# A change to a kernel

A Trainium2 kernel in raw Bass for eight cores. Each change is traced through the code before it is run; then its result is given, and at the end why.

## The inputs

From the reference program:

~~~python
D_MODEL = 1024
BATCH = 1
SEQ = 1024
DEPTH = 1
DEC_BATCH = 1
DEC_SEQ = 64
PAST_LEN = 1024
CHUNK = 64
HEAD_DIM = 64
N_HEADS = (D_MODEL // 2) // HEAD_DIM
ATT_DIM = N_HEADS * HEAD_DIM
CONV_DIM = D_MODEL // 2
CONV_W = 3
MIX_DIM = ATT_DIM + CONV_DIM
IN_DIM = 4 * ATT_DIM + N_HEADS + 4 * CONV_DIM
SPLIT_POINTS = (ATT_DIM, 2 * ATT_DIM, 3 * ATT_DIM, 4 * ATT_DIM, 4 * ATT_DIM + N_HEADS,
                4 * ATT_DIM + N_HEADS + CONV_DIM, 4 * ATT_DIM + N_HEADS + 2 * CONV_DIM,
                4 * ATT_DIM + N_HEADS + 3 * CONV_DIM)
Q_BLOCK = 128
ATTN_SCALE = HEAD_DIM ** -0.5
EPS = 1e-6
NEG = -1e30
kernel_name = "fox_shortconv_parallel_hybrid_step"
_drawn_inputs = setup_inputs
def setup_inputs(seed: int = 0) -> dict:
    key = jax.random.key(seed)
    ks = jax.random.split(key, 16)
    f32 = jnp.float32
    x_prompt = jax.random.normal(ks[0], (BATCH, SEQ, D_MODEL), f32)
    x_sample = jax.random.normal(ks[1], (DEC_BATCH, DEC_SEQ, D_MODEL), f32)
    cache_k = jax.random.normal(ks[2], (DEPTH, DEC_BATCH, PAST_LEN, N_HEADS, HEAD_DIM), f32)
    cache_v = jax.random.normal(ks[3], (DEPTH, DEC_BATCH, PAST_LEN, N_HEADS, HEAD_DIM), f32)
    cache_logf = jax.nn.log_sigmoid(3.0 + jax.random.normal(ks[4], (DEPTH, DEC_BATCH, PAST_LEN, N_HEADS), f32))
    state_conv = 0.5 * jax.random.normal(ks[5], (DEPTH, DEC_BATCH, CONV_W - 1, CONV_DIM), f32)
    norm_g = 1.0 + 0.01 * jax.random.normal(ks[6], (DEPTH, D_MODEL), f32)
    w_in = jax.random.normal(ks[7], (DEPTH, D_MODEL, IN_DIM), f32) * D_MODEL ** -0.5
    b_f = jax.random.uniform(ks[8], (DEPTH, N_HEADS), f32, minval=1.0, maxval=6.0)
    q_norm_g = 1.0 + 0.01 * jax.random.normal(ks[9], (DEPTH, HEAD_DIM), f32)
    k_norm_g = 1.0 + 0.01 * jax.random.normal(ks[10], (DEPTH, HEAD_DIM), f32)
    conv_w = jax.random.normal(ks[11], (DEPTH, CONV_W, CONV_DIM), f32) * CONV_W ** -0.5
    att_out_g = 1.0 + 0.01 * jax.random.normal(ks[12], (DEPTH, ATT_DIM), f32)
    conv_out_g = 1.0 + 0.01 * jax.random.normal(ks[13], (DEPTH, CONV_DIM), f32)
    w_out = jax.random.normal(ks[14], (DEPTH, MIX_DIM, D_MODEL), f32) * (0.5 * MIX_DIM ** -0.5)
    return {"x_prompt": x_prompt, "x_sample": x_sample, "cache_k": cache_k, "cache_v": cache_v,
            "cache_logf": cache_logf, "state_conv": state_conv, "norm_g": norm_g, "w_in": w_in,
            "b_f": b_f, "q_norm_g": q_norm_g, "k_norm_g": k_norm_g, "conv_w": conv_w,
            "att_out_g": att_out_g, "conv_out_g": conv_out_g, "w_out": w_out}
def setup_inputs(seed=0):
    import zlib
    import numpy as np
    out = dict(_drawn_inputs(seed))
    spreads = {}
    factors = {'cache_logf': 27.115,
     'state_conv': 9.285,
     'norm_g': 3.817,
     'q_norm_g': 8.0,
     'k_norm_g': 5.107,
     'att_out_g': 64.0,
     'conv_out_g': 64.0}
    for name, (base, spread) in spreads.items():
        noise = np.random.default_rng([zlib.crc32(name.encode()), seed]).standard_normal(out[name].shape)
        drawn = base * np.exp(spread * noise) if base else spread * noise
        out[name] = __import__('jax').numpy.asarray(drawn.astype(out[name].dtype))
    for name, factor in factors.items():
        out[name] = (out[name] * factor).astype(out[name].dtype)
    return out
~~~

## The kernel

This version passes the check below. Parts that the changes do not touch are left out, as marked.

~~~python
from contextlib import ExitStack
import concourse.bass as bass
from concourse import mybir
ALU = mybir.AluOpType
ACT = mybir.ActivationFunctionType
AX = mybir.AxisListType.X
F32 = mybir.dt.float32
F32R = mybir.dt.float32r
BF16 = mybir.dt.bfloat16
NCORES = 8
P = 128
DM = 1024
KD = DM // P
NH = 8
HD = 64
AD = NH * HD
CD = 512
CJ = CD // P
SEQ = 1024
NS = 64
QS = 10
PAST = 1024
PB = SEQ // P
OWN = PB - 1
NT = PB
NEW = PB
NB = 2 * PB + 1
EPS = 1e-6
HALO = 2
YC = P + QS
# ... lines 31 to 33 left out
KVF = 2 * AD + NH
CHUNKS = [(0, 320), (320, 640), (640, KVF)]
# ... lines 36 to 41 left out
NOUT = DM // P
OUT_ITEMS = [("z", 0), ("z", 1), ("z", 2), ("z", 3), ("a", 0), ("a", 1), ("a", 2), ("a", 3)]
SMALL = {}
for _name, _n in (("gx", KD), ("gq", 1), ("gk", 1), ("gk_row", HD), ("ga_g", CJ), ("gc_g", CJ), ("tap", CJ * 3), ("past", CJ * 2),
                  ("b_bc", NH), ("vis", NB), ("bias", NB)):
    SMALL[_name] = (sum(n for _, n in SMALL.values()), _n)
NSMALL = sum(n for _, n in SMALL.values())
TILES = list(range(PB))
# ... lines 50 to 61 stand in the diff
    with ctx:
        LIMIT = 229368
        def region(first, end=LIMIT):
            spot = [first]
            def put(name, shape, dt):
                size = 2 if dt == BF16 else 4
                for n in shape[1:]:
                    size *= n
                t = nc.alloc_sbuf_tensor_at(name, shape, dt, offset=spot[0])
                spot[0] += (size + 31) // 32 * 32
                assert spot[0] <= end, (name, spot[0], end)
                return t
            return put, spot
        put, spot = region(16512)
        squares_f = put("squares_f", [P, 2 * P], F32)
        ident, upto_f = squares_f[:, 0:P], squares_f[:, P:2 * P]
# ... lines 78 to 86 left out
        gx, gq, gk, gk_row, ga_g, gc_g, tap, past, b_bc, vis, bias = (small_f[:, c0:c0 + n] for c0, n in SMALL.values())
# ... lines 88 to 107 left out
        rden = put("rden", [P, NH + 1], F32)
        ho = put("ho", [P, KD, OC], F32)
        r_own = put("r_own", [P, OC], F32)
        own_at = spot[0]
        scratch = put("scratch", [P, KD * OC], F32)
        own_sq = scratch[:, :].rearrange("p (k n) -> p k n", k=KD)
        q_f = scratch[:, 0:CJ * YC].rearrange("p (j n) -> p j n", j=CJ)
        q_sq = scratch[:, CJ * YC:2 * CJ * YC].rearrange("p (j n) -> p j n", j=CJ)
        gates, _ = region(own_at, spot[0])
        gc = gates("gc", [P, CJ, YC], F32)
        ga = gates("ga", [P, CJ, YC], F32)
        z_at = spot[0]
        z = put("z", [P, CJ, YC], F32)
        masks_f = region(z_at, spot[0])[0]("masks_f", [P, MASKS], F32)
        z_inv = put("z_inv", [P, YC], F32)
        conv_at = spot[0]
        z_sq = put("z_sq", [P, CJ, YC], F32)
        conv, _ = region(conv_at, spot[0])
# ... lines 126 to 128 left out
        a_sq = region(conv_at, spot[0])[0]("a_sq", [P, CJ, YC], F32)
# ... lines 130 to 134 left out
        v_at = spot[0]
        v_sb = put("v_sb", [P, NT, AD], F32)
        k_fresh = region(v_at + K_NEW_IN * AD * 4, v_at + PB * AD * 4)[0]("k_fresh", [NS, AD], F32)
        keys_at = spot[0]
        k_sq = put("k_sq", [P, AD], F32)
        kn = put("kn", [P, 2, AD], F32)
        keys_end = spot[0]
# ... lines 142 to 148 stand in the diff
        put, spot = region(first)
        x_at = first + 2 * KD * KVF * 4
        w_hi = put("w_hi", [P, KD, KVF], F32R)
# ... lines 152 to 158 stand in the diff
        sel = put("sel", [P, NH, P], F32R)
        neg_ct = put("neg_ct", [P, NB * P], F32R)
        sums_at = spot[0]
        total = put("total", [P, NB, NH], F32)
        before = put("before", [P, NB, NH], F32)
# ... lines 164 to 166 left out
        sums_end = spot[0]
        pt_s = put("pt_s", [P, PB + 1, P], F32)
        prob = put("prob", [P, 2, SEQ], F32)
        pt = put("pt", [P, 2, PB, 2, P], F32)
        assert spot[0] <= x_at + KD * 2 * P * 4
# ... lines 172 to 176 left out
        assert spot[0] <= x_at + KD * 2 * P * 4
        put, spot = region(x_at + KD * 2 * P * 4)
        ckt = put("ckt", [P, CJ, PAST], F32)
        y_out = put("y_out", [P, NOUT, YC], F32)
        put, _ = region(sums_at, sums_end)
        y_sum = put("y_sum", [P, 3, YC], F32)
        ps = ctx.enter_context(nc.psum_tensor("ps", [P, 8, 512], F32))
        sem = lambda name: ctx.enter_context(nc.semaphore(name))
        consts_loaded = sem("consts_loaded")
        small_loaded = sem("small_loaded")
        x_first_loaded = [sem("x_first_loaded_0"), sem("x_first_loaded_1")]
# ... lines 188 to 194 stand in the diff
        cache_lf_loaded = sem("cache_lf_loaded")
        residual_loaded = sem("residual_loaded")
        k_stored = sem("k_stored")
        v_stored = sem("v_stored")
        lf_stored = sem("lf_stored")
# ... lines 200 to 203 left out
        dve_chain = sem("dve_chain")
# ... lines 205 to 214 left out
        w_low_made = sem("w_low_made")
# ... lines 216 to 231 left out
        own_normed = sem("own_normed")
# ... lines 233 to 244 left out
        z_normed = sem("z_normed")
        gates_made = sem("gates_made")
        z_gated = sem("z_gated")
# ... lines 248 to 259 left out
        den_inverted = sem("den_inverted")
        p_turned = sem("p_turned")
        p_taken_dve = sem("p_taken_dve")
        p_taken_act = sem("p_taken_act")
# ... lines 264 to 269 left out
        weighed = sem("weighed")
        att_put = sem("att_put")
# ... lines 272 to 290 left out
        def slot(b):
            return (b + RAW) % SLOTS
        def block(b):
            i = slot(b)
            return w_raw[:, i, 0:KD * P] if i < RAW else ring[:, i - RAW, :]
        def out_block(branch, n):
            return NOWN + OUT_ITEMS.index((branch, n // 2))
        def block_ready(b):
            return block_loaded[slot(b)], 16 * ((b + RAW) // SLOTS + (slot(b) >= RAW))
        def block_used(b):
            if b < NOWN:
                return block_made, b + 1
            branch, m = OUT_ITEMS[b - NOWN]
            return (out_z_made if branch == "z" else out_a_made), 2 * m + 2
        def own_cols(kind):
# ... lines 306 to 312 stand in the diff
        def x_raw(p):
            return (xr1 if p == 1 else xr0)[:, :].rearrange("p (k n) -> p k n", n=P)
        C_GROUPS = [(0, 4, True), (4, 8, True), (8, 12, False), (12, 16, True), (16, 17, False)]
        S_BANK = 5
        def c_taken(g):
# ... lines 318 to 320 left out
        def c_turned_at(g):
            s0, s1, _ = C_GROUPS[g]
# ... lines 323 to 326 left out
        def _(sp):
# ... lines 328 to 330 left out
                    sp.wait_ge(x_low_made, p if p > 2 else 1)
                sp.dma_start(x_raw(p), x_tiles[t]).then_inc(x_loaded[p % 2], 16)
            def load_x_part(p, k0, k1, loaded):
                sp.dma_start(x_raw(p)[:, k0:k1, :], x_tiles[TILES[p]][:, k0:k1, :]).then_inc(loaded, 16)
            def load_xt(p):
# ... lines 336 to 353 stand in the diff
                sp.dma_start(block(b), w_blocks[b]).then_inc(block_loaded[i], 16)
            sp.dma_start(small_f[:, :], small).then_inc(small_loaded, 16)
            load_w(0)
            load_x_part(0, 0, XK, x_first_loaded[0])
            load_x_part(1, 0, XK, x_first_loaded[1])
            load_w(1)
            load_x_part(0, XK, KD, x_loaded[0])
# ... lines 361 to 382 stand in the diff
                load_x(p + 1)
                load_block(3 * p)
                load_xt(p + 1)
                load_block(3 * p + 1)
# ... lines 387 to 391 left out
            for b in range(3 * LAST - 1, NOWN):
                load_block(b)
# ... lines 394 to 399 left out
            for b in range(NOWN, NOWN + 2):
                load_block(b)
            sp.wait_ge(chunk_made, 3 * NT)
            sp.dma_start(cv[:, :, :], cached_v).then_inc(cache_v_loaded, 16)
            load_block(NOWN + 2)
# ... lines 405 to 408 left out
            load_block(NOWN + 3)
# ... lines 410 to 415 left out
            for b in range(NOWN + 4, NOWN + NOUT):
                load_block(b)
            for j in range(0, NOUT, 2):
                sp.wait_ge(y_made, min(j + 2, NOUT - 1))
                if j + 2 == NOUT:
# ... lines 421 to 426 left out
            sp.wait_ge(y_stored, 16 * NOUT // 2)
        @program.scalar
        def _(act):
            def x_high(p):
                act.wait_ge(x_loaded[p % 2], 16 * (p // 2 + 1))
                if p >= 2:
                    act.wait_ge(chunk_made, 3 * (p - 1))
                k0 = XK if p < 2 else 0
                act.copy(x_view(p)[:, k0:KD, 0, :], x_raw(p)[:, k0:KD, :]).then_inc(x_high_made, 1)
            def x_first(p):
# ... lines 437 to 444 stand in the diff
                act.wait_ge(xt_loaded, 16 * (p + 1))
                act.activation(xt[:, :], xt[:, :], ACT.Square, accum_out=x_ss[:, t:t + 1]).then_inc(x_squared, 1)
                act.wait_ge(x_squared, p + 1)
                act.activation(x_rms[:, t:t + 1], x_ss[:, t:t + 1], ACT.Sqrt, scale=1.0 / DM, bias=eps_c[:, :]).then_inc(x_rooted, 1)
            def chunk_ready(p, c):
                act.wait_ge(chunk_made, chunks_made(p, c))
            def chunk_view(p, c):
                c0, c1 = CHUNKS[c]
                return ps[:, chunk_bank(p, c), 0:c1 - c0]
# ... lines 454 to 458 left out
            def square_b(p):
# ... lines 460 to 466 left out
                act.activation(v_sb[:, t, 0:V_B], bank[:, K_B:K_B + V_B], ACT.Copy, scale=x_inv[:, t:t + 1])
            def k_root(p):
# ... lines 469 to 471 left out
                act.activation(k_rms[:, t, :], k_ss[:, t, :], ACT.Sqrt, scale=1.0 / HD, bias=k_eps[:, t:t + 1]).then_inc(k_rooted, 1)
            def take_vf(p):
# ... lines 474 to 477 left out
                act.activation(v_sb[:, t, V_B:AD], bank[:, 0:V_C], ACT.Copy, scale=x_inv[:, t:t + 1])
                act.activation(fx[:, t, :], bank[:, V_C:V_C + NH], ACT.Copy, scale=x_inv[:, t:t + 1]).then_inc(vf_taken, 1)
            def kt_high(p):
# ... lines 481 to 483 left out
                if p == 0:
                    act.activation(kt_new[:, :, :], bank[:, :, 0:NS], ACT.Copy, scale=gk[:, :])
                for odd, (r, _) in enumerate(HALVES):
                    ins = act.copy(kt[r, odd:NH:2, t * P:(t + 1) * P], bank[r])
                ins.then_inc(kt_high_made, 1)
# ... lines 489 to 491 left out
            w_high(0, 0, W_FIRST)
            x_first(0)
            w_high(0, W_FIRST, KVF)
            x_first(1)
            w_high(1)
            x_high(0)
# ... lines 498 to 518 stand in the diff
            take_vf(1)
            tok(2)
            for p in range(2, LAST):
                if p > 2:
                    x_high(p + 1)
                square_a(p)
                if p == 4:
                    act.wait_ge(q_summed, 2)
                    for n in range(2):
                        act.activation(q_sq[:, 2 * n:2 * n + 2, :], ps[:, 6 + n, 0:2 * YC].rearrange("p (j n) -> p j n", n=YC), ACT.Sqrt,
                                       scale=1.0 / HD, bias=eps_c[:, :]).then_inc(q_rooted, 1)
# ... lines 530 to 538 left out
                tok(p + 1)
# ... lines 540 to 543 left out
                if p == 5:
                    act.wait_ge(q_scaled, 1)
                    for odd, (r, other) in enumerate(HALVES):
                        for to in (r, other):
                            ins = act.copy(qp_hi[to, odd:NH:2, :], q_f[r, :, 0:P])
                    ins.then_inc(q_high_made, 1)
# ... lines 550 to 560 left out
            act.activation(z_inv[:, :], ps[:, 7, 0:YC], ACT.Sqrt, scale=1.0 / CD, bias=eps_c[:, :]).then_inc(z_rooted, 1)
# ... lines 562 to 565 left out
            def take_c(g):
                s0, s1, _ = C_GROUPS[g]
# ... lines 568 to 581 left out
            def p_second(i):
                act.wait_ge(p_turned, 2 * i + 4)
                if i >= 4:
                    act.wait_ge(weighed, i // 2 - 1)
                act.copy(pt[:, i // 2 % 2, CJ:PB, i % 2, :], ps[:, 6, :].rearrange("p (b n) -> p b n", n=P)).then_inc(p_taken_act, 1)
            def att_high(j):
                act.wait_ge(att_put, j + 1)
# ... lines 589 to 592 left out
            act.activation(ga[:, :, :], ga[:, :, :], ACT.Silu).then_inc(gates_made, 1)
            act.activation(gc[:, :, :], gc[:, :, :], ACT.Silu).then_inc(gates_made, 1)
# ... lines 595 to 598 left out
            act.copy(pt_s[0:NS, NEW, :], ps[0:NS, 6, 0:P]).then_inc(p_taken_act, 1)
            soft(1)
            p_second(0)
            for i in range(2, NH):
                soft(i)
                if i == 2:
                    act.wait_ge(sample_weighed, 1)
                    act.wait_ge(sample_den_made, 1)
                    act.activation(o_s[:, :], ps[:, 2, 0:P], ACT.Copy, scale=rden[:, NH:NH + 1]).then_inc(o_taken, 1)
# ... lines 608 to 617 left out
            act.activation(a_inv[:, :], ps[:, 6, 0:YC], ACT.Sqrt, scale=1.0 / AD, bias=eps_c[:, :]).then_inc(a_rooted, 1)
        @program.gpsimd
        def _(pool):
# ... lines 621 to 626 left out
            pool.memset(head_ones[0:HD, 0:HD], 1.0).then_inc(pads_made, 1)
            pool.memset(head_ones[HD:P, HD:P], 1.0).then_inc(pads_made, 1)
            pool.wait_ge(pads_made, 7)
            pool.wait_ge(own_squared, 1)
            for n, half in enumerate((CJ, 2, 1)):
# ... lines 632 to 644 left out
            for n in range(NOUT - 1):
# ... lines 646 to 649 left out
        def _(dve):
            done = [0]
            def link(ins):
                done[0] += 1
                ins.then_inc(dve_chain, 1)
                dve.wait_ge(dve_chain, done[0])
            def x_low(p):
                dve.wait_ge(x_high_made, p + 1)
                v = x_view(p)
                ks = slice(XK if p < 2 else 0, KD)
                dve.tensor_tensor(v[:, ks, 1, :], x_raw(p)[:, ks, :], v[:, ks, 0, :].bitcast(F32), ALU.subtract).then_inc(x_low_made, 1)
            def x_first(p):
                dve.wait_ge(x_first_high, p + 1)
                v = x_view(p)
                dve.tensor_tensor(v[:, 0:XK, 1, :], x_raw(p)[:, 0:XK, :], v[:, 0:XK, 0, :].bitcast(F32), ALU.subtract).then_inc(x_first_low, 1)
# ... lines 665 to 671 stand in the diff
                dve.wait_ge(x_rooted, p + 1)
                dve.tensor_scalar(k_eps[:, t:t + 1], x_ss[:, t:t + 1], EPS / DM, EPS * EPS, ALU.mult, ALU.add)
                dve.reciprocal(x_inv[:, t:t + 1], x_rms[:, t:t + 1]).then_inc(x_inverted, 1)
            def k_sum(p):
                t = TILES[p]
                dve.wait_ge(k_squared, p + 1)
                dve.tensor_reduce(k_ss[:, t, :], k_sq[:, :].rearrange("p (h d) -> p h d", h=NH), AX, ALU.add).then_inc(k_summed, 1)
            def k_norm(p):
                t = TILES[p]
                heads = lambda a: a.rearrange("p (h d) -> p h d", d=HD)
# ... lines 682 to 685 left out
                na = K_A // HD
                for c, (h0, h1) in enumerate(((0, na), (na, NH))):
                    src = ps[:, chunk_bank(p, c), 0:(h1 - h0) * HD]
                    dve.tensor_tensor(heads(kn[:, p % 2, h0 * HD:h1 * HD]), heads(src),
                                      k_inv[:, t, h0:h1].unsqueeze(2).to_broadcast([P, h1 - h0, HD]), ALU.mult).then_inc(k_taken, 1)
                if t in (0, OWN):
# ... lines 692 to 694 left out
                    dve.tensor_tensor(heads(out[:, :]), heads(kn[0:r, p % 2, :]),
                                      gk_row[0:r, :].unsqueeze(1).to_broadcast([r, NH, HD]), ALU.mult).then_inc(k_gained, 1)
            def kt_low(p):
# ... lines 698 to 701 left out
                for odd, (r, other) in enumerate(HALVES):
                    ins = dve.tensor_tensor(kt[other, odd:NH:2, cols], bank[r], kt[r, odd:NH:2, cols].bitcast(F32), ALU.subtract)
                ins.then_inc(kt_low_made, 1)
            def take_block(b):
# ... lines 706 to 709 left out
                if kind in "qag":
                    to = {"q": q_f, "a": ga, "g": gc}[kind]
# ... lines 712 to 715 left out
                if kind == "h":
                    for to, c0, n in ((0, 0, HALO + P), (HALO + P, HALO + YC, HALO), (UC - QS + HALO, HALO + P, QS)):
                        ins = dve.tensor_tensor(u_sb[:, to:to + n], got[:, c0:c0 + n], c_sb[:, c0:c0 + n], ALU.mult)
                    ins.then_inc(block_taken, 1)
# ... lines 720 to 724 left out
                    link(dve.tensor_scalar(y_cv[:, :], u_sb[:, 0:UC], tap[:, j, 0:1], None, ALU.mult))
                    for n in (1, 2):
                        link(dve.scalar_tensor_tensor(out=y_cv[:, :], in0=u_sb[:, n:n + UC], scalar=tap[:, j, n:n + 1],
                                                      in1=y_cv[:, :], op0=ALU.mult, op1=ALU.add))
                if kind == "B":
# ... lines 730 to 741 stand in the diff
                link(dve.reciprocal(q_sq, q_sq))
                link(dve.tensor_tensor(q_f, q_f, q_sq, ALU.mult))
                for j in range(CJ):
                    for half in range(2):
                        r = slice(half * HD, (half + 1) * HD)
                        ins = dve.tensor_scalar(qs[r, j, half * QS:(half + 1) * QS], q_f[r, j, S0:YC], gq_new[r, :], None, ALU.mult)
                ins.then_inc(q_ready, 1)
                dve.tensor_scalar(q_f[:, :, 0:P], q_f[:, :, 0:P], gq_prompt[:, :], None, ALU.mult).then_inc(q_scaled, 1)
            dve.memset(eps_c[:, :], EPS).then_inc(consts_made, 1)
            dve.wait_ge(small_loaded, 16)
            w_lower(0, 0, W_FIRST)
            x_first(0)
            w_lower(0, W_FIRST, KVF)
            x_first(1)
            w_lower(1)
            x_low(0)
            w_lower(2)
            x_low(1)
# ... lines 760 to 775 stand in the diff
            dve.tensor_copy(mask_s_b[:, :], masks_f[:, P:P + NS])
            dve.tensor_copy(sel_s[:, :], masks_f[:, P + NS:MASKS]).then_inc(consts_made, 1)
# ... lines 778 to 783 stand in the diff
            take_block(1)
            tok(2)
            for p in range(2, LAST):
                b = OWN_AT[p][0]
                if p == 2:
# ... lines 789 to 794 left out
                else:
                    x_low(p + 1)
                    if p == 6:
                        dve.wait_ge(q_high_made, 1)
                        dve.wait_ge(pads_made, 7)
                        for odd, (r, _) in enumerate(HALVES):
                            ins = dve.tensor_tensor(qp_lo[r, odd:NH:2, :], q_f[r, :, 0:P], qp_hi[r, odd:NH:2, :].bitcast(F32),
                                                    ALU.subtract)
                        ins.then_inc(q_ready, 1)
# ... lines 804 to 808 left out
                tok(p + 1)
# ... lines 810 to 813 left out
            link(dve.tensor_tensor(fx[:, :, :], fx[:, :, :], b_bc[:, :].unsqueeze(1).to_broadcast([P, NT, NH]), ALU.add))
            link(dve.tensor_scalar(f2[:, :, :], fx[:, :, :], -1.0, None, ALU.mult))
# ... lines 816 to 820 left out
            dve.tensor_tensor(z[:, :, :], z[:, :, :], z_inv[:, :].unsqueeze(1).to_broadcast([P, CJ, YC]), ALU.mult).then_inc(z_normed, 1)
# ... lines 822 to 827 left out
            link(dve.tensor_tensor(f4[:, :, :], f4[:, :, :], f1[:, :, :], ALU.mult))
            link(dve.tensor_tensor(f3[:, :, :], f3[:, :, :], f4[:, :, :], ALU.add))
            dve.wait_ge(pads_made, 3)
            dve.scalar_tensor_tensor(out=lf[:, 0:PB, :], in0=fx[:, 0:PB, :], scalar=0.0, in1=f3[:, 0:PB, :], op0=ALU.min, op1=ALU.subtract)
# ... lines 832 to 838 left out
            link(dve.tensor_tensor(total[:, :, :], ps[:, 7, n:2 * n].rearrange("p (b h) -> p b h", h=NH),
                                   vis[:, :].unsqueeze(2).to_broadcast([P, NB, NH]), ALU.mult))
            link(dve.memset(before[:, 0:NEW + 2:NEW + 1, :], 0.0))
            for b in range(1, PB):
# ... lines 843 to 846 left out
            link(dve.tensor_tensor(before[:, :, :], before[:, :, :], bias[:, :].unsqueeze(2).to_broadcast([P, NB, NH]), ALU.subtract))
            link(dve.scalar_tensor_tensor(out=neg_c[:, :, :], in0=ps[:, 7, 0:n].rearrange("p (b h) -> p b h", h=NH), scalar=-1.0,
                                          in1=before[:, :, :], op0=ALU.mult, op1=ALU.subtract))
# ... lines 850 to 853 left out
            for half in range(2):
                first_of = sel_s[:, half * QS:P:QUAD].bitcast(F32)
                ins = dve.tensor_copy(sel[:, half:NH:2, :], first_of.unsqueeze(2).to_broadcast([P, CJ, P]))
            ins.then_inc(sel_made, 1)
            take_block(22)
            take_block(23)
            def take_c(g):
                s0, s1, _ = C_GROUPS[g]
# ... lines 862 to 868 left out
            def top(i):
                dve.wait_ge(scored, i + 2)
                s = score_bank(i)
                dve.tensor_reduce(neg_max[:, i:i + 1], ps[:, s:s + 2, :].rearrange("p b n -> p (b n)"), AX,
                                  ALU.max, negate=True).then_inc(max_made, 1)
            def invert_den(i):
                dve.wait_ge(exp_made, i + 2)
                dve.reciprocal(rden[:, i:i + 1], den[:, i:i + 1]).then_inc(den_inverted, 1)
            def p_first(i):
                dve.wait_ge(p_turned, 2 * i + 3)
                if i >= 4:
                    dve.wait_ge(weighed, i // 2 - 1)
                dve.tensor_copy(pt[:, i // 2 % 2, 0:CJ, i % 2, :], ps[:, 5, :].rearrange("p (b n) -> p b n", n=P)).then_inc(p_taken_dve, 1)
            def put_att(j):
                c0 = j % 2 * P
                dve.wait_ge(weighed, j + 1)
                link(dve.tensor_copy(rden_b[:, :], ps[:, 7, 2 * P + c0:3 * P + c0]))
                dve.tensor_tensor(att_t[:, j, 0:P], ps[:, 7, c0:c0 + P], rden_b[:, :], ALU.mult).then_inc(att_put, 1)
                dve.wait_ge(att_put, j + 1)
                dve.scalar_tensor_tensor(out=att_g[:, j, :], in0=att_t[:, j, :], scalar=ga_g[:, j:j + 1], in1=ga[:, j, :],
                                         op0=ALU.mult, op1=ALU.mult).then_inc(att_gated, 1)
            def put_z(n):
                dve.wait_ge(out_z_made, n + 1)
                dve.tensor_tensor(y_out[:, n, :], ps[:, Z_BANKS[n], 0:YC], y_out[:, n, :], ALU.add).then_inc(out_z_put, 1)
            take_c(3)
            take_c(0)
# ... lines 895 to 912 stand in the diff
                        r = slice(half * HD, (half + 1) * HD)
# ... lines 914 to 938 stand in the diff
            def finish(n):
                dve.wait_ge(out_a_made, n + 1)
                if n < NOUT - 1:
                    if n >= 3:
                        dve.wait_ge(y_made, n - 2)
                    dve.tensor_tensor(y_sum[:, n % 3, :], ps[:, A_BANKS[n], 0:YC], a_inv[:, :], ALU.mult).then_inc(y_normed, 1)
                else:
                    dve.wait_ge(y_made, n - 2)
                    link(dve.tensor_tensor(y_sum[:, n % 3, :], ps[:, A_BANKS[n], 0:YC], a_inv[:, :], ALU.mult))
                    dve.tensor_tensor(y_out[:, n, :], y_out[:, n, :], y_sum[:, n % 3, :], ALU.add).then_inc(y_last_made, 1)
            for n in range(NOUT):
                finish(n)
        @program.tensor
        def _(pe):
# ... lines 953 to 956 left out
            def chunk(p, c, k):
                c0, c1 = CHUNKS[c]
                x = x_view(p)
                w = slice(c0, c1)
                return product(ps[:, chunk_bank(p, c), 0:c1 - c0], x[:, k, 0, :], x[:, k, 1, :], w_hi[:, k, w], w_lo[:, k, w],
                               k == 0, k == KD - 1)
            def chunk_whole(p, c):
# ... lines 964 to 968 left out
                for k in range(KD):
                    m = chunk(p, c, k)
                m.then_inc(chunk_made, 1)
            def turn_k(p):
# ... lines 973 to 978 left out
                for j in range(CJ):
                    m = pe.transpose(ps[:, 5, j * P:(j + 1) * P], kn[:, p % 2, j * P:(j + 1) * P], ident)
                m.then_inc(k_turned, 1)
            def own_block(b):
                w = block(b).rearrange("p (k n) -> p k n", k=KD)
# ... lines 984 to 986 left out
                for k in range(KD):
                    m = pe.matmul(out, w[:, k, :], ho[:, k, cols], start=k == 0, stop=k == KD - 1)
                m.then_inc(block_made, 1)
            def own(b):
                if b == 0:
                    pe.wait_ge(own_normed, 1)
                elif b in (2, 3):
                    pe.wait_ge(k_taken, 4)
                elif b >= 4:
# ... lines 996 to 998 left out
            for n in range(WARM):
                pe.matmul(ps[:, 7, 0:P], ones_f[:, :], ones_f[:, :], start=True, stop=True)
            for k in range(KD):
                if k:
                    pe.wait_ge(w_low_made, k + 1)
                else:
                    pe.wait_ge(w_first_low, 1)
                for p in range(2):
                    if k == 0:
                        pe.wait_ge(x_first_low, p + 1)
                    elif k == XK:
                        pe.wait_ge(x_low_made, p + 1)
                    for c in range(3):
                        if k == 0 and p == 0 and c == 1:
                            pe.wait_ge(w_low_made, 1)
# ... lines 1014 to 1020 stand in the diff
            own(1)
            for p in range(2, LAST):
                b = OWN_AT[p][0]
                pe.wait_ge(x_low_made, p + 1)
                chunk_whole(p, 0)
# ... lines 1026 to 1060 left out
            def turn_c():
                turned = lambda s: neg_c2[:, s, :, :].rearrange("p h n -> p (h n)")
                pe.transpose(ps[0:2 * NH, 1, 0:P], turned(NB - 1), ident).then_inc(c_turned, 1)
                for n in range(CJ):
                    for g in range(CJ):
                        m = pe.matmul(ps[QUAD * g:QUAD * g + 2 * NH, 0, n * P:(n + 1) * P], turned(CJ * g + n), ident, start=True, stop=True)
# ... lines 1067 to 1072 left out
            pe.wait_ge(kt_low_made, PB)
# ... lines 1074 to 1078 left out
            def score_sample():
                for g in (4, 2, 3):
                    pe.wait_ge(*c_taken(g))
                for half in range(2):
                    c0 = (NEW + 1) * P + half * 512
                    pe.matmul(ps[:, S_BANK + half, :], sel_s[:, :], neg_ct[:, c0:c0 + 512], start=False, stop=True, skip_group_check=True)
# ... lines 1085 to 1089 left out
            def score(i):
                if i == 0:
                    pe.wait_ge(sel_made, 1)
                    pe.wait_ge(q_ready, 2)
                    pe.wait_ge(kt_low_made, PB)
                    pe.wait_ge(*c_taken(0))
                    pe.wait_ge(*c_taken(1))
                elif i == 1:
# ... lines 1098 to 1108 left out
            def turn_p(i):
                pe.wait_ge(exp_made, i + 2)
                for g in range(2):
                    if g:
                        pe.wait_ge(p_taken_act, i + 1)
                    elif i:
                        pe.wait_ge(p_taken_dve, i)
                    for n in range(CJ):
                        b = CJ * g + n
                        m = pe.transpose(ps[:, 5 + g, n * P:(n + 1) * P], prob[:, i % 2, b * P:(b + 1) * P], ident)
                    m.then_inc(p_turned, 1)
            def turn_sample():
                pe.wait_ge(exp_made, 1)
                for b in range(PB):
                    m = pe.transpose(ps[:, 2 if b < CJ else 7, b % CJ * P:(b % CJ + 1) * P], p_s[:, b * P:(b + 1) * P], ident)
                m.then_inc(p_turned, 1)
                pe.transpose(ps[0:NS, 6, 0:P], p_s[:, PAST:PAST + NS], ident).then_inc(p_turned, 1)
            def weigh_sample(part):
                pe.wait_ge(sample_p_taken, part + 1)
                if part == 0:
                    pe.wait_ge(cache_v_loaded, 16)
                for b in range(CJ * part, CJ * part + CJ):
                    for j in range(CJ):
                        rows_j = slice(j * QUAD, (j + 1) * QUAD)
                        pe.matmul(ps[rows_j, 2, 0:P], pt_s[:, b, rows_j], cv[:, b, j * P:(j + 1) * P], start=b == 0, stop=False)
                if part:
                    pe.wait_ge(p_taken_act, 1)
                    for j in range(CJ):
# ... lines 1137 to 1161 stand in the diff
                w = block(b).rearrange("p (i k n) -> p i k n", i=2, k=CJ)
                if k0 == 0:
                    pe.wait_ge(*block_ready(b))
                for k in range(k0, k1):
                    if branch == "a":
                        pe.wait_ge(att_gated, k + 1)
                    m = pe.matmul(ps[:, bank, 0:YC], w[:, n % 2, k, :], src[:, k, :], start=k == 0, stop=k == CJ - 1)
                if k1 == CJ:
                    m.then_inc(out_z_made if branch == "z" else out_a_made, 1)
            def out_z(n):
                bank = Z_BANKS[n]
                if n == 0:
                    pe.wait_ge(z_gated, 1)
                    pe.wait_ge(sample_put, 1)
                if bank == 2:
                    last = max([m for m in range(n) if Z_BANKS[m] == bank], default=-1)
                    if last >= 0:
                        pe.wait_ge(out_z_put, last + 1)
                else:
                    pe.wait_ge(exp_made, NH + 1 if bank == 3 else NH)
                project("z", n, bank, 0, CJ)
            def out_a_bank(n):
# ... lines 1184 to 1186 left out
                elif bank in Z_BANKS:
                    pe.wait_ge(out_z_put, max(m for m in range(NOUT) if Z_BANKS[m] == bank) + 1)
                elif bank == 5:
                    pe.wait_ge(p_taken_dve, NH)
                else:
                    pe.wait_ge(exp_made, NH + 1)
            score_sample()
# ... lines 1194 to 1201 stand in the diff
                    weigh_sample(1)
# ... lines 1203 to 1221 stand in the diff
                project("a", n, A_BANKS[n], 0, CJ - 1)
            pe.wait_ge(a_folded, CJ - 1)
            pe.wait_ge(p_taken_act, NH + 1)
            pe.matmul(ps[:, 6, 0:YC], ones_f[:, :], a_sq[:, 0, :], start=True, stop=True).then_inc(a_summed, 1)
            for n in range(EARLY):
                project("a", n, A_BANKS[n], CJ - 1, CJ)
            for n in range(EARLY, NOUT):
# ... lines 1229 to 1231 left out
_OUTS = [("y_t", (P, NOUT, YC)), ("k_own", (P, AD)), ("v_own", (P, AD)), ("lf_own", (P, NH)), ("k_new", (NS, AD)),
         ("v_new", (NS, AD)), ("lf_new", (NS, NH)), ("last_u", (P, CJ, 4))]
def kernel(**inputs):
# ... lines 1235 to 1241 left out
    def by_row_block(m):
        return np.ascontiguousarray(m.reshape(KD, P, -1).transpose(1, 0, 2))
# ... lines 1244 to 1246 left out
    outs = [by_row_block(a["w_out"][0][:, j * P:(j + 1) * P]) for j in range(NOUT)]
    for branch, m in OUT_ITEMS:
        rows = slice(CJ, KD) if branch == "z" else slice(0, CJ)
# ... lines 1250 to 1252 left out
    shared = {
        "w_kvf": by_row_block(np.concatenate([w[:, AD:3 * AD], w[:, f0:f0 + NH]], axis=1)),
        "w_blocks": np.stack(blocks).reshape(NOWN + NOUT, P, KD * P),
        "cached_kt": a["cache_k"][0, 0].reshape(PAST, CJ, P).transpose(2, 1, 0),
        "cached_v": a["cache_v"][0, 0].reshape(PB, P, AD).transpose(1, 0, 2),
        "cached_lf": a["cache_logf"][0, 0].reshape(PB, P, NH).transpose(1, 0, 2),
        "squares": np.concatenate([np.eye(P, dtype=np.float32), (q[:, None] <= q[None, :]).astype(np.float32)], axis=1),
    }
    gains = {
        "gx": a["norm_g"][0].reshape(KD, P).T, "gq": np.tile(a["q_norm_g"][0], 2)[:, None], "gk": np.tile(a["k_norm_g"][0], 2)[:, None],
        "gk_row": np.broadcast_to(a["k_norm_g"], (P, HD)), "ga_g": by_channel(a["att_out_g"])[:, :, 0],
        "gc_g": by_channel(a["conv_out_g"])[:, :, 0], "tap": by_channel(a["conv_w"][0]), "b_bc": np.broadcast_to(a["b_f"], (P, NH)),
# ... lines 1265 to 1275 left out
    for c in range(NCORES):
        tile_0 = x[0:P] if c == last_core else fresh
        order = [b for b in range(PB - 1) if b != c][c == last_core:] + [c]
# ... lines 1279 to 1289 left out
        seen = np.array([c == last_core] + [b <= c for b in order] + [True] * (NB - PB))
# ... lines 1291 to 1295 left out
        after = np.arange(NS)[None, :] > q0 + row[:, None] % QUAD % QS
# ... lines 1297 to 1310 left out
    heads = lambda m: m.reshape(1, 1, -1, NH, HD)
# ... lines 1312 to 1316 left out
~~~

## The check

Each version is built for the chip and then run in the instruction-level simulator with its race detector on. The run must end, and the outputs must be finite and agree with the reference within bounds. A version can fail by a data race, a semaphore race, a deadlock, NaN or inf, wrong values, a read of memory that it has not written, or a refusal by the build. The simulator fills memory that was never written with NaN and refuses most reads of bytes that still belong to an earlier tile.

## Change 1, to the kernel above

~~~diff
--- before.py
+++ after.py
@@ -50,12 +50,13 @@
 XK = 2
 W_FIRST = CHUNKS[0][1]
 HALVES = [(slice(0, HD), slice(HD, P)), (slice(HD, P), slice(0, HD))]
-WARM = 12
+WARM = 21
 QUAD = 32
 MASKS = P + NS + P
 K_NEW_IN = 6
 RAW = 3
 SLOTS = RAW + 4
+RAWS = RAW + 2
 def build(nc, x_tiles, x_rows, x_own, w_kvf, w_blocks, small, squares, masks, cached_kt, cached_v,
           cached_lf, y_t, k_own, v_own, lf_own, k_new, v_new, lf_new, last_u):
     ctx = ExitStack()
@@ -142,7 +143,8 @@
         w_raw = put("w_raw", [P, RAW, KVF], F32)
         ring_at = spot[0]
         ring = put("ring", [P, SLOTS - RAW, KD * P], F32)
-        early, _ = region(ring_at + KD * P * 4, spot[0])
+        early, _ = region(ring_at, spot[0])
+        w_raw_3 = early("w_raw_3", [P, KVF], F32)
         xr1 = early("xr1", [P, KD * P], F32)
         xo = early("xo", [P, KD, OC], F32)
         first = spot[0]
@@ -152,7 +154,10 @@
         w_lo = put("w_lo", [P, KD, KVF], F32R)
         xh = put("xh", [P, 2, KD * 2 * P], F32R)
         xr0 = put("xr0", [P, KD * P], F32)
+        xt_at = spot[0]
         xt = put("xt", [P, DM], F32)
+        w_raw_4 = region(xt_at)[0]("w_raw_4", [P, KVF], F32)
+        w_raws = [w_raw[:, n, :] for n in range(RAW)] + [w_raw_3[:, :], w_raw_4[:, :]]
         k_out = k_sq
         put, spot = region(first)
         cv = put("cv", [P, PB, AD], F32)
@@ -188,7 +193,7 @@
         x_loaded = [sem("x_loaded_0"), sem("x_loaded_1")]
         xt_loaded = sem("xt_loaded")
         xo_loaded = sem("xo_loaded")
-        raw_loaded = [sem(f"raw_loaded_{i}") for i in range(RAW)]
+        raw_loaded = [sem(f"raw_loaded_{i}") for i in range(RAWS)]
         block_loaded = [sem(f"block_loaded_{i}") for i in range(SLOTS)]
         cache_k_loaded = [sem("cache_k_loaded_0"), sem("cache_k_loaded_1")]
         cache_v_loaded = sem("cache_v_loaded")
@@ -306,7 +311,7 @@
             return slice(0, OC) if kind in "Ch" else slice(HALO, HALO + YC)
         def score_bank(i):
             return 3 if i % 2 else 0
-        Z_BANKS = [2, 2, 2, 2, 0, 1, 2, 3]
+        Z_BANKS = [2, 2, 2, 2, 2, 0, 1, 3]
         A_BANKS = [0, 1, 2, 3, 4, 5, 0, 1]
         def x_view(p):
             return xh[:, 1 - p % 2, :].rearrange("p (k s n) -> p k s n", s=2, n=P)
@@ -336,18 +341,23 @@
                 t = TILES[p]
                 if p:
                     sp.wait_ge(x_squared, p)
+                else:
+                    sp.wait_ge(w_low_made, RAWS)
                 sp.dma_start(xt[:, :], x_rows[t * P:(t + 1) * P, :]).then_inc(xt_loaded, 16)
             def load_w(k):
-                if k >= RAW:
-                    sp.wait_ge(w_low_made, k - RAW + 1)
-                sp.dma_start(w_raw[:, k % RAW, :], w_kvf[:, k, :]).then_inc(raw_loaded[k % RAW], 16)
+                if k >= RAWS:
+                    sp.wait_ge(w_low_made, k - RAWS + 1)
+                sp.dma_start(w_raws[k % RAWS], w_kvf[:, k, :]).then_inc(raw_loaded[k % RAWS], 16)
             def load_block(b):
                 i = slot(b)
                 if b >= SLOTS:
                     sp.wait_ge(*block_used(b - SLOTS))
                 elif i < RAW:
                     sp.wait_ge(w_low_made, KD)
+                elif i == RAW:
+                    sp.wait_ge(w_low_made, RAW + 1)
                 elif i == RAW + 1:
+                    sp.wait_ge(w_low_made, RAW + 1)
                     sp.wait_ge(x_low_made, 2)
                 elif i > RAW + 1:
                     sp.wait_ge(own_normed, 1)
@@ -361,22 +371,22 @@
             load_w(2)
             load_x_part(1, XK, KD, x_loaded[1])
             load_w(3)
+            load_w(4)
             sp.dma_start(xo[:, :, :], x_own).then_inc(xo_loaded, 16)
-            load_w(4)
+            load_w(5)
+            load_w(6)
+            load_w(7)
+            load_xt(0)
             sp.dma_start(squares_f[:, :], squares).then_inc(consts_loaded, 16)
             sp.dma_start(masks_f[:, :], masks).then_inc(consts_loaded, 16)
-            load_w(5)
-            load_xt(0)
-            load_w(6)
-            load_w(7)
             load_block(0)
+            load_block(1)
             load_x(2)
             load_xt(1)
-            load_block(1)
+            load_block(2)
+            load_block(3)
             load_xt(2)
             sp.dma_start(lf[:, NEW + 1:NB, :], cached_lf).then_inc(cache_lf_loaded, 16)
-            load_block(2)
-            load_block(3)
             load_block(4)
             for p in range(2, LAST):
                 load_block(3 * p - 1)
@@ -437,8 +447,8 @@
                 act.wait_ge(x_first_loaded[p], 16)
                 act.copy(x_view(p)[:, 0:XK, 0, :], x_raw(p)[:, 0:XK, :]).then_inc(x_first_high, 1)
             def w_high(k, c0=0, c1=KVF):
-                act.wait_ge(raw_loaded[k % RAW], 16 * (k // RAW + 1))
-                act.activation(w_hi[:, k, c0:c1], w_raw[:, k % RAW, c0:c1], ACT.Copy, scale=gx[:, k:k + 1]).then_inc(
+                act.wait_ge(raw_loaded[k % RAWS], 16 * (k // RAWS + 1))
+                act.activation(w_hi[:, k, c0:c1], w_raws[k % RAWS][:, c0:c1], ACT.Copy, scale=gx[:, k:k + 1]).then_inc(
                     w_high_made if c1 == KVF else w_first_high, 1)
             def tok(p):
                 t = TILES[p]
@@ -498,21 +508,20 @@
             w_high(2)
             x_high(1)
             w_high(3)
+            w_high(4)
             act.wait_ge(xo_loaded, 16)
             act.activation(own_sq, xo[:, :, :], ACT.Square).then_inc(own_squared, 1)
-            w_high(4)
-            w_high(5)
+            for k in range(5, KD):
+                w_high(k)
             act.wait_ge(own_summed, 1)
             act.activation(r_own[:, :], ps[:, 6, 0:OC], ACT.Sqrt, scale=1.0 / DM, bias=eps_c[:, :]).then_inc(own_rooted, 1)
             tok(0)
-            for k in range(6, KD):
-                w_high(k)
-            tok(1)
             square_a(0)
             square_b(0)
             x_high(2)
             k_root(0)
             take_vf(0)
+            tok(1)
             square_a(1)
             square_b(1)
             k_root(1)
@@ -665,7 +674,7 @@
             def w_lower(k, c0=0, c1=KVF):
                 high, low, n = (w_high_made, w_low_made, k + 1) if c1 == KVF else (w_first_high, w_first_low, 1)
                 dve.wait_ge(high, n)
-                dve.scalar_tensor_tensor(out=w_lo[:, k, c0:c1], in0=w_raw[:, k % RAW, c0:c1], scalar=gx[:, k:k + 1],
+                dve.scalar_tensor_tensor(out=w_lo[:, k, c0:c1], in0=w_raws[k % RAWS][:, c0:c1], scalar=gx[:, k:k + 1],
                                          in1=w_hi[:, k, c0:c1].bitcast(F32), op0=ALU.mult, op1=ALU.subtract).then_inc(low, 1)
             def tok(p):
                 t = TILES[p]
@@ -730,12 +739,11 @@
                     dve.tensor_tensor(z[:, j, 0:P], got[:, 0:P], y_cv[:, 0:P], ALU.mult)
                     dve.tensor_tensor(z[:, j, S0:YC], got[:, S0:YC], y_cv[:, UC - QS:UC], ALU.mult).then_inc(block_taken, 1)
                     dve.wait_ge(block_taken, b + 1)
-            def own_norm(k0, k1):
-                for k in range(k0, k1):
+            def own_norm():
+                for k in range(KD):
                     ins = dve.scalar_tensor_tensor(out=ho[:, k, :], in0=xo[:, k, :], scalar=gx[:, k:k + 1], in1=r_own[:, :],
                                                    op0=ALU.mult, op1=ALU.mult)
-                if k1 == KD:
-                    ins.then_inc(own_normed, 1)
+                ins.then_inc(own_normed, 1)
             def q_norm():
                 dve.wait_ge(pads_made, 3)
                 dve.wait_ge(q_rooted, 2)
@@ -760,16 +768,12 @@
             w_lower(3)
             link(dve.tensor_scalar(gq_new[:, :], gq[:, :], HD ** -0.5, None, ALU.mult))
             dve.tensor_tensor(gq_prompt[:, :], gq_new[:, :], gk[:, :], ALU.mult)
-            for k in range(4, 6):
+            for k in range(4, KD):
                 w_lower(k)
             dve.wait_ge(own_rooted, 1)
             link(dve.reciprocal(r_own[:, :], r_own[:, :]))
-            own_norm(0, 3)
-            w_lower(6)
-            own_norm(3, KD)
-            w_lower(7)
+            own_norm()
             tok(0)
-            tok(1)
             dve.wait_ge(consts_loaded, 32)
             dve.tensor_copy(ident_b[:, :], ident)
             dve.tensor_copy(future_b[:, :], masks_f[:, 0:P])
@@ -778,6 +782,7 @@
             k_sum(0)
             x_low(2)
             k_norm(0)
+            tok(1)
             k_sum(1)
             k_norm(1)
             take_block(0)
@@ -895,18 +900,25 @@
             take_c(1)
             top_sample()
             top(0)
+            top(1)
             dve.wait_ge(exp_made, 1)
             dve.reciprocal(rden[:, NH:NH + 1], den[:, NH:NH + 1]).then_inc(sample_den_made, 1)
             dve.wait_ge(p_turned, 1)
             for half, bank in enumerate((2, 7)):
                 dve.tensor_copy(pt_s[:, CJ * half:CJ * half + CJ, :], ps[:, bank, :].rearrange("p (b n) -> p b n", n=P)).then_inc(
                     sample_p_taken, 1)
-            top(1)
             invert_den(0)
             p_first(0)
             for i in range(2, NH):
                 top(i)
                 invert_den(i - 1)
+                if i == 2:
+                    dve.wait_ge(gates_made, 2)
+                    dve.wait_ge(z_normed, 1)
+                    for j in range(CJ):
+                        ins = dve.scalar_tensor_tensor(out=z[:, j, :], in0=z[:, j, :], scalar=gc_g[:, j:j + 1], in1=gc[:, j, :],
+                                                       op0=ALU.mult, op1=ALU.mult)
+                    ins.then_inc(z_gated, 1)
                 if i == 3:
                     dve.wait_ge(o_turned, 1)
                     for half in range(2):
@@ -914,25 +926,19 @@
                         src = ps[r, 2, P:2 * P].rearrange("p (j n) -> p j n", n=QUAD)
                         ins = dve.tensor_copy(att_t[r, :, S0:YC], src[:, :, half * QS:(half + 1) * QS])
                     ins.then_inc(sample_put, 1)
-                    dve.wait_ge(gates_made, 2)
-                    dve.wait_ge(z_normed, 1)
-                    for j in range(CJ):
-                        ins = dve.scalar_tensor_tensor(out=z[:, j, :], in0=z[:, j, :], scalar=gc_g[:, j:j + 1], in1=gc[:, j, :],
-                                                       op0=ALU.mult, op1=ALU.mult)
-                    ins.then_inc(z_gated, 1)
-                if i in (4, 6):
-                    put_att(i // 2 - 2)
-                p_first(i - 1)
                 if i == 4:
                     dve.wait_ge(residual_loaded, 16)
                 if i >= 4:
                     put_z(i - 4)
+                if i in (5, 7):
+                    put_att(i // 2 - 2)
+                p_first(i - 1)
             invert_den(NH - 1)
+            p_first(NH - 1)
+            put_z(4)
             put_att(2)
-            p_first(NH - 1)
-            for n in range(4, 7):
+            for n in range(5, NOUT):
                 put_z(n)
-            put_z(7)
             put_att(3)
             dve.wait_ge(a_rooted, 1)
             link(dve.reciprocal(a_inv[:, :], a_inv[:, :]))
@@ -1014,7 +1020,7 @@
                         m = chunk(p, c, k)
                         if k == KD - 1:
                             m.then_inc(chunk_made, 1)
-                if k == 3:
+                if k == 5:
                     pe.wait_ge(own_folded, 3)
                     pe.matmul(ps[:, 6, 0:OC], ones_f[:, :], own_sq[:, 0, :], start=True, stop=True).then_inc(own_summed, 1)
             own(0)
@@ -1137,25 +1143,22 @@
                         rows_j = slice(j * QUAD, (j + 1) * QUAD)
                         m = pe.matmul(ps[rows_j, 2, 0:P], pt_s[0:NS, NEW, rows_j], v_sb[0:NS, 0, j * P:(j + 1) * P], start=False, stop=True)
                     m.then_inc(sample_weighed, 1)
-            def weigh(p, part):
-                if part == 0:
-                    pe.wait_ge(p_taken_dve, 2 * p + 2)
-                    if p >= 2:
-                        pe.wait_ge(att_put, p - 1)
-                    pe.wait_ge(den_inverted, 2 * p + 2)
-                    for n, (r, _) in enumerate(HALVES):
-                        i = 2 * p + n
-                        pe.matmul(ps[r, 7, (2 + p % 2) * P:(3 + p % 2) * P], rden[:, i:i + 1].to_broadcast([P, HD]), ident,
-                                  start=True, stop=True)
-                else:
-                    pe.wait_ge(p_taken_act, 2 * p + 3)
+            def weigh(p):
+                pe.wait_ge(p_taken_dve, 2 * p + 2)
+                pe.wait_ge(p_taken_act, 2 * p + 3)
+                if p >= 2:
+                    pe.wait_ge(att_put, p - 1)
+                pe.wait_ge(den_inverted, 2 * p + 2)
+                for n, (r, _) in enumerate(HALVES):
+                    i = 2 * p + n
+                    pe.matmul(ps[r, 7, (2 + p % 2) * P:(3 + p % 2) * P], rden[:, i:i + 1].to_broadcast([P, HD]), ident,
+                              start=True, stop=True)
                 cols = slice(p % 2 * P, (p % 2 + 1) * P)
-                for b in range(CJ * part, CJ * part + CJ):
+                for b in range(PB):
                     for n, (r, _) in enumerate(HALVES):
                         m = pe.matmul(ps[r, 7, cols], v_sb[:, b, p * P + n * HD:p * P + (n + 1) * HD], pt[:, p % 2, b, n, :],
                                       start=b == 0, stop=b == PB - 1)
-                if part:
-                    m.then_inc(weighed, 1)
+                m.then_inc(weighed, 1)
             def project(branch, n, bank, k0, k1):
                 b = out_block(branch, n)
                 src = z if branch == "z" else att_g
@@ -1194,8 +1197,8 @@
             score(0)
             score(1)
             turn_sample()
+            turn_p(0)
             weigh_sample(0)
-            turn_p(0)
             for i in range(2, NH):
                 score(i)
                 if i == 2:
@@ -1203,19 +1206,19 @@
                 elif i == 3:
                     pe.wait_ge(o_taken, 1)
                     pe.transpose(ps[:, 2, P:2 * P], o_s[:, :], ident).then_inc(o_turned, 1)
-                if i >= 3:
-                    weigh((i - 3) // 2, (i - 3) % 2)
+                if i in (4, 6):
+                    weigh(i // 2 - 2)
                 if i >= 4:
-                    out_z(i - 4)
+                    out_z(i - 3)
                 turn_p(i - 1)
-            weigh(2, 1)
-            out_z(4)
+                if i == 3:
+                    out_z(0)
+            weigh(2)
             out_z(5)
             turn_p(NH - 1)
             out_z(6)
             out_z(7)
-            weigh(3, 0)
-            weigh(3, 1)
+            weigh(3)
             EARLY = 3
             for n in range(EARLY):
                 out_a_bank(n)
~~~

### Trace

1. Hunks in order.
- `WARM` goes 12 to 21, and `RAWS = 5` is new.
- `w_raw_3` joins the `early` region at `ring_at`. `w_raw_4` lies over `xt`. `raw_loaded` gets five semaphores.
- `Z_BANKS` becomes `[2,2,2,2,2,0,1,3]`.
- `load_xt(0)`, `load_w` and `load_block` get new waits, and the SP order changes.
- `w_high`, `w_lower`, `own_norm` and `tok(1)` are reordered on ACT and DVE. The own sum moves to `k == 5`.
- DVE tail: `top(1)` is earlier, z gating moves to i=2, `put_att` moves to i=5 and 7 and then after `p_first(NH - 1)`.
- PE tail: `weigh` is unsplit at i=4 and 6, `out_z` starts at i=3, and `turn_p(0)` goes before `weigh_sample(0)`.

2. Bytes at `ring_at`. KVF = 1032, so `w_raw_3` takes 0–4128 and `xr1` 4128–8224. The column ranges give OC = 142, so `xo` takes 4544 bytes, 8224–12768. The ring has 16384. Ring slot 0 (0–4096) overlaps only `w_raw_3`: block 0 waits `w_low_made` 4, which follows `w_lower(3)`, and k=8 does not exist. Slot 1 (4096–8192) also touches `xr1`: it waits `w_low_made` 4 and `x_low_made` 2. Slot 2 (8192–12288) touches the last 32 bytes of `xr1` and `xo`: `own_normed` comes after `x_low(1)` in DVE's FIFO. Slot 3 waits for the same.

3. `w_raw_4` is 4128 bytes over a 4096-byte `xt`. Relative to `x_at`, xh takes 16384 and xr0 4096, so `xt` starts at 20480 and `w_raw_4` ends at 24608. The later `y_out` starts at 8192 + 16384 = 24576 and ends at 28992, so space is no larger than before. Its first 32 bytes are shared with `w_raw_4`, but SP has already passed `sp.wait_ge(w_low_made, RAWS)` in `load_xt(0)` before any late load.

4. Weight loads. k=0..4 need no slot wait. k=5,6,7 wait `w_low_made` 1, 2, 3 and count their semaphores to 32. ACT reads `w_raws[k % RAWS]` after `16 * (k // RAWS + 1)`: k=4 gives 16, k=7 on semaphore 2 gives 32. No slot has two loads in flight.

5. Can the start deadlock? SP stops at `load_xt(0)` until `w_low_made` 5, which needs only loads already issued. ACT then waits `own_summed`, which PE gives at k=5 after `w_low_made` 6 and `own_folded` 3. DVE runs `w_lower(4..7)` before waiting `own_rooted`. `tok(0)` needs `xt_loaded` 16, issued by then. `load_x(2)` is issued before `load_xt(1)` waits `x_squared` 1. `x_high(2)` therefore gets its data before `k_root(0)`, and DVE's `x_low(2)` follows. `tok(1)` on both engines follows tile 0's key work, as the loop does for later tiles. There is no cycle.

6. Z banks. n=0..4 use bank 2, each after `out_z_put` n. n=5,6 use banks 0,1 after `exp_made` 8, which is score 6. n=7 uses bank 3 after `exp_made` 9. `put_z` runs 0..7 in order. `out_a_bank` computes 6, 7, 5 and 8 for banks 0, 1, 2 and 3. `out_z(0)` waits `z_gated` and `sample_put`, both given by DVE by i=3.

7. Tail progress. `turn_p(0)` needs `exp_made` 2 and `p_taken_act` 1. The ACT lines before it are partly left out, but the printed copy of bank 6 follows `turn_sample`. DVE i=4 `put_z(0)` follows PE's `out_z(0)` of i=3. At i=5 `put_att(0)` needs `weighed` 1, given at PE i=4. At PE i=7 `out_z(4)` needs `put_z(3)`, which DVE reaches after `top(7)`, whose `score(7)` is earlier on PE. At the end `weigh(3)` needs `p_taken_dve` 8 and `att_put` 2, both reachable. The printed waits make no cycle.

8. Bank 7: `put_att(j)` reads columns `c0` and `2 * P + c0`; `weigh(p)` writes the other parity's columns when p = j+1. Bytes differ, the bank and quadrants do not. What orders `put_att(0)` before `weigh(1)`? `weigh(1)` waits `p_taken_dve` 4, `p_taken_act` 5 and `den_inverted` 4; the `att_put` wait applies only `if p >= 2`.
Formerly `put_att(0)` stood at i=4 in front of `p_first(3)`, the increment to 4. Now it stands at i=5 in front of `p_first(4)`, the increment to 5.
PE's last printed DVE facts before `weigh(1)` are `out_z_put` 2, from `put_z(1)`, and `p_taken_dve` 4. Both precede `put_att(0)`.

9. The same for the others. `weigh(2)` waits `p_taken_dve` 6 and `att_put` 1. PE's `out_z(4)` adds `out_z_put` 4, yet `put_att(1)` comes after `put_z(3)` and before the increment to 7. `weigh(3)` waits `p_taken_dve` 8, from `p_first(NH - 1)`, which now precedes `put_att(2)`; `att_put` 2 covers only `put_att(1)`. So three pairs have lost the order that DVE's FIFO gave.
One unseen route remains: `p_taken_act` could carry it if the left-out ACT lines put `att_high` before `p_second`. Those lines are not printed.

10. Does disjoint columns excuse it? The Trainium skill's PSUM page says no: a TensorE write and a VectorE read of one bank and quadrant at once collide even at disjoint columns, and the rule is to guard by bank and quadrant. In time the PE work between (`turn_p`, `score(6)`) probably separates the first pair, and `out_z(6)` and `out_z(7)` may separate the last. That is distance, not a wait.

11. Other checks. Rden matmuls use `start=True` after the prior group in bank 7 has stopped, so no open sum is cleared. `pt` pair 0 is rewritten by `p_first(4)` after `weighed` 1. Z gating at i=2 waits `gates_made` 2 and `z_normed`. Operands keep legal engines and memories.

12. Weighing. Loads, aliases, counts and values close. What stays open is bank 7, where `put_att(0)`, `put_att(1)` and `put_att(2)` are unordered with the next `weigh`. The likely failure is a PSUM bank conflict, first at `weigh(1)`. It stays uncertain because the bytes are disjoint, the timing may separate them, and the hidden ACT lines may order them.

Verdict before the run: it fails with a data race (chance of passing: 44 in 100).

### Result

The version failed with a data race.

~~~text
PsumBankConflict: PSUM bank conflict (core 0): PE WRITE(ps) and the earlier DVE READ(ps) both use PSUM bank 7, partitions 0-31, and nothing orders them: the earlier instruction is DVE instruction #235 and engine PE is only synchronized with DVE instructions through #233.
Prior Instruction I-1074 : DVE TensorTensor wait:S[dve_chain]>=51 out=[dt.float32@att_t_124_set:[[552, 128], [1, 128]]] in=[dt.float32@ps_set+3584:[[4096, 128], [1, 128]], dt.float32@rden_b_123_set:[[128, 128], [1, 128]]] op=AluOpType.mult  update:S[att_put]++1
Current Instruction I-2345 :  PE Matmult wait:S[den_inverted]>=4 out=[dt.float32@ps_set+3968:[[4096, 64], [1, 128]]] in=[dt.float32@squares_f_49_set:[[256, 128], [1, 128]], dt.float32@rden_77_set+2:[[9, 128], [0, 64]]] start_tensor_calc=True stop_tensor_calc=True tile_size=(128, 64) tile_position=(0, 0) 
~~~

## Trying a fix

Steps 8 and 9 found it. PE's `ps_set+3968` is bank 7, column 384, with rden index 2: `weigh(1)`. DVE #235 reads `ps_set+3584`, column 0: `put_att(0)`, while PE knows DVE only through #233. The same slip leaves `weigh(2)` and `weigh(3)` unordered; each needs `att_put` to reach `p`.

~~~diff
--- before.py
+++ after.py
@@ -1147,6 +1147,6 @@
                 pe.wait_ge(p_taken_dve, 2 * p + 2)
                 pe.wait_ge(p_taken_act, 2 * p + 3)
-                if p >= 2:
-                    pe.wait_ge(att_put, p - 1)
+                if p:
+                    pe.wait_ge(att_put, p)
                 pe.wait_ge(den_inverted, 2 * p + 2)
                 for n, (r, _) in enumerate(HALVES):
~~~

`att_put` reaching `p` puts both bank 7 reads of `put_att(p - 1)` before any write of `weigh(p)`, for all three pairs. The new waits need DVE to advance: `put_att(0)` needs `weighed` 1 and `out_z(1)`, `put_att(1)` needs `weighed` 2 and `out_z(3)`, `put_att(2)` needs `turn_p(NH - 1)` and `out_z(4)`. PE issues each of these earlier, so no printed cycle arises. Left-out ACT lines or a hidden second fault remain the smaller risk. Chance of passing: 87 in 100.

The patched version passed the check.

The run confirms that `att_put` reaching `p` clears the conflict at `weigh(1)` and that the new waits do not deadlock; the patched version was not run on a chip. The patch cures the fault: the reading instruction itself raises `att_put`. It gives up no part of the change, only the overlap of `weigh(p)` with `put_att(p - 1)`, which the bank rule forbids. For `weigh(2)` and `weigh(3)`, no run tested the new wait alone.

## Why change 1 failed

The rule comes from the message and from the Trainium skill's PSUM page: a TensorE write and a VectorE read in one bank and quadrant collide, even at disjoint columns. Before the change, VectorE's queue put each `put_att` in front of the `p_first` whose `p_taken_dve` count the next `weigh` waits for. A chip has no order here either, so an overlap would raise the error and can corrupt the read. Whether they overlap in time is not run.

The trace in hindsight. Step 8 decided it, finding the pair `put_att(0)` and `weigh(1)` and the facts TensorE holds at that point. Step 10 holds as to the rule.

The result settles step 9's open route for the first pair: the left-out ScalarE lines do not order it through `p_taken_act` 5, since TensorE reaches only #233. Step 10's guess that timing separates the pair is not settled by a simulator.

Step 9's other two pairs, `put_att(1)` with `weigh(2)` and `put_att(2)` with `weigh(3)`, stand unordered in the failing version by the printed waits; the run stopped before it could show them. The patched version orders both, because it waits `att_put` 2 and 3.

Steps 5 and 7 rested partly on left-out lines.

To carry over. When a VectorE read of a PSUM bank moves behind the instruction whose increment TensorE waits on, check that the next TensorE write into that bank and quadrant, at any columns, is still ordered after that read: by a wait at or before the write for a count raised by the read or by a later compute instruction or drain of VectorE, or by a chain of such waits through another engine.
